# A change to a kernel

A Trainium2 kernel in raw Bass. Each change is traced through the code before it is run; then its result is given, and at the end why.

## The inputs

From the reference program:

~~~python
D_MODEL = 1024
BATCH = 1
SEQ = 256
DEPTH = 2
HEAD_DIM = 64
N_FOX = 6
N_DSA = 5
N_SB = 5
N_IDX_HEADS = 8
IDX_DIM = 64
TOPK_MAX = 256
N_MEM = 256
N_CA_HEADS = 4
CA_HEAD_DIM = 128
D_FF = 2816
ROPE_THETA = 10000.0
Q_BLOCK = 128
NORM_EPS = 1e-6
N_BRANCH = 3
HALF_STEP = 0.5
FGATE_BIAS_OFFSET = 3.0
FOX_W = N_FOX * HEAD_DIM
DSA_W = N_DSA * HEAD_DIM
SB_W = N_SB * HEAD_DIM
CA_W = N_CA_HEADS * CA_HEAD_DIM
IN_SPLITS = (3 * FOX_W, N_FOX, 3 * DSA_W, N_IDX_HEADS * IDX_DIM, IDX_DIM, N_IDX_HEADS, 3 * SB_W, N_BRANCH * D_MODEL)
D_IN = 3 * FOX_W + N_FOX + 3 * DSA_W + N_IDX_HEADS * IDX_DIM + IDX_DIM + N_IDX_HEADS + 3 * SB_W + N_BRANCH * D_MODEL
MIX_WIDTH = D_MODEL
SSD_HEADS = 8
SSD_HEAD_DIM = 64
SSD_INNER = SSD_HEADS * SSD_HEAD_DIM
SSD_GROUPS = 2
SSD_STATE = 128
SSD_CONV = 4
SSD_CHUNK = 256
SSD_XBC = SSD_INNER + 2 * SSD_GROUPS * SSD_STATE
SC_HEADS = 4
SC_HEAD_DIM = 64
SC_WIDTH = SC_HEADS * SC_HEAD_DIM
SC_CONV = 3
NSA_HEADS = 4
NSA_HEAD_DIM = 64
def setup_inputs(seed=0):
    out = dict(first_inputs(seed))
    for name, value in second_inputs(seed + 1).items():
        if name != "x":
            out[name + "_2"] = value
    return out
def setup_inputs(seed=0):
    import zlib
    import numpy as np
    out = dict(_drawn_inputs(seed))
    spreads = {}
    factors = {'ca_norm': 6.855,
     'mem_norm': 6.093,
     'ssd_d_2': 5.052,
     'ssd_norm_w_2': 3.205,
     'cmp_k_pos_2': 64.0,
     'cmp_v_pos_2': 28.475,
     'ffn_norm_w_2': 3.147,
     'ffn_conv_b_2': 3.199,
     'final_norm_w_2': 8.691,
     'ffn2_norm': 3.374}
    for name, (base, spread) in spreads.items():
        noise = np.random.default_rng([zlib.crc32(name.encode()), seed]).standard_normal(out[name].shape)
        drawn = base * np.exp(spread * noise) if base else spread * noise
        out[name] = jnp.asarray(drawn.astype(out[name].dtype))
    for name, factor in factors.items():
        out[name] = (out[name] * factor).astype(out[name].dtype)
    return out
~~~

## The kernel

This version passes the check below. Parts that the changes do not touch are left out, as marked.

~~~python
import numpy as np
import concourse.bass as bass
from concourse import mybir
from contextlib import ExitStack
F32 = mybir.dt.float32
I32 = mybir.dt.int32
ALU = mybir.AluOpType
ACT = mybir.ActivationFunctionType
AX = mybir.AxisListType
P = 128
D = 1024
S = 256
T = S // P
C = D // P
DEPTH = 2
HD = 64
N_FOX, N_DSA, N_SB, N_IDX = 6, 5, 5, 8
FOX_W, DSA_W, SB_W = N_FOX * HD, N_DSA * HD, N_SB * HD
CA_H, CA_W = 4, 512
# ... lines 20 to 27 left out
O_FQ, O_FK, O_FV = 0, FOX_W, 2 * FOX_W
# ... lines 29 to 38 left out
Z_Z, Z_X = 0, SSD_W
# ... lines 40 to 47 left out
N_CMP = (S - CMP_BLOCK) // CMP_STRIDE + 1
def constants():
    i = np.arange(P)
    inc = (i[:, None] <= i[None, :]).astype(np.float32)
    rot = np.zeros((P, P), np.float32)
# ... lines 53 to 94 left out
class Banks:
# ... lines 96 to 105 left out
    def released(self, name="dve_released"):
        return self.n.value(name) + sum(p == name for p in self.pending)
def build(nc, io, out, plan, found):
    const_at, _ = constants()
    n_const = sum(w for _, w in const_at.values())
    ctx = ExitStack()
    with ctx:
# ... lines 113 to 122 left out
        rope = sb("rope", [P, 2, 2, S])
# ... lines 124 to 134 left out
        a4 = sb("a4", [P, 4, S])
# ... lines 136 to 139 left out
        bank = [ctx.enter_context(nc.psum_tensor(f"bank{i}", [P, 512], F32)) for i in range(8)]
        def K(name, a=0, b=None):
            o, w = const_at[name]
            return consts[:, o + a:o + (w if b is None else b)]
# ... lines 144 to 170 left out
        hsT = cw(C, S)
# ... lines 172 to 176 left out
        V_F, V_FF, V_D = 0, FOX_W, FOX_W + N_FOX
# ... lines 178 to 180 left out
        oT = ca(C, S)
        xr = ca(2, S)
        ca = Carve(arena)
        cqT, ckT, cv, coT = ca(CA_H, S), ca(CA_H, S), ca(T, CA_W), ca(CA_H, S)
# ... lines 185 to 189 left out
        yT = ca(C, S)
        pcT = ca(NSA_H, S)
        xr2 = ca(2, S)
# ... lines 193 to 196 left out
        mT0 = g3[:, 0:C * S]
# ... lines 198 to 205 left out
        lf, lfn, lf2, lf3, cq = (cs_(T, 8) for _ in range(5))
# ... lines 207 to 211 left out
        sem = {name: ctx.enter_context(nc.semaphore(name)) for name in (
            [f"weights_in{r}" for r in range(RING)]
            + ["ident_in", "x_in0", "x_in1", "consts_in",
# ... lines 215 to 219 left out
               "proj_done",
# ... lines 221 to 230 left out
               "sums_ready",
               "mean_summed",
# ... lines 233 to 238 stand in the diff
               "mem_squared", "mem_rstd_done", "mem_scaled", "mem_ready", "memg_ready",
               "softplus_in", "softplus_out",
# ... lines 241 to 248 left out
        def seen(engine, kind):
            i = seen_at.get((engine, kind), 0)
            seen_at[engine, kind] = i + 1
            return bank[where[kind][i]]
        UP1 = ([("fq", i, O_FQ + P * i, P) for i in range(3)] + [("fk", i, O_FK + P * i, P) for i in range(3)]
# ... lines 254 to 259 left out
        ROPED = ("iq", "ik", "dq", "dk")
        TOK1 = [[(O_FV, 256, V_F)],
# ... lines 262 to 264 left out
        UP2 = ([("z", i, Z_Z + P * i, P) for i in range(4)] + [("xbc", i, Z_X + P * i, P) for i in range(8)]
               + [("sc", i, Z_SC + P * i, P) for i in range(6)] + [("nq", i, Z_Q + P * i, P) for i in range(2)]
               + [("kv", 0, Z_KC, P), ("ks", 0, Z_KS, -HD), ("kw", 0, Z_KW, -HD)])
# ... lines 268 to 276 left out
        def tile_parts(tiles):
            parts = []
            for j, (_, _, o, w) in enumerate(tiles):
                parts += [(j * P, o, -w), (j * P - w, o, -w)] if w < 0 else [(j * P, o, w)]
            return parts
        def tok_parts(cols):
            parts, a = [], 0
            for o, w, _ in cols:
                parts.append((a, o, w))
# ... lines 286 to 290 left out
        class Loader:
            def __init__(self, sp, n):
                self.sp, self.n, self.g, self.used = sp, n, 0, [None] * RING
            def slot(self, used_by):
                last = self.used.pop(0)
                self.used.append(used_by)
# ... lines 297 to 320 left out
            def ffn(self, w_gu, w_down, l, ff):
                for f in range(-(-ff // P)):
                    width = min(P, ff - f * P)
# ... lines 324 to 326 left out
        def _(sp):
# ... lines 328 to 330 left out
            xr_ = io["x"][0].rearrange("(t p) d -> p t d", p=P)
# ... lines 332 to 397 left out
        def _(pe):
            n = Counts()
            banks = Banks(n, where)
            slots = Slots(n)
            def free(kind, releaser="dve_released"):
                last = banks.oldest()
                if last:
                    pe.wait_ge(sem[last[0]], last[1])
                return bank[banks.take(kind, releaser)]
# ... lines 407 to 415 left out
            def tok(b, t, view, width, src):
                for c in range(C):
                    mm = pe.matmul(b[:, 0:width], src[:, c, t * P:(t + 1) * P], view[:, c, 0:width],
                                   start=(c == 0), stop=(c == C - 1))
# ... lines 420 to 435 left out
            def down(src, chunks, ready, last_rows=P):
# ... lines 437 to 449 left out
                for s in range(tail):
                    view = load(s)
                    for k in (2 * s, 2 * s + 1):
                        pe.wait_ge(*ready(k))
                        for m in range(C):
# ... lines 455 to 464 left out
            def ffn(ff, between=None, gated=True):
                n_f = -(-ff // P)
                base = banks.released("gu_ready")
                for f in range(n_f):
                    width = min(P, ff - f * P)
# ... lines 470 to 474 left out
                    for half in range(2):
                        b = free("up_done", "gu_ready" if gated and half else "dve_released")
                        up(b, view, half * P, width, xg if 2 * f < EARLY else hT, first=(f == 0 and half == 0))\
                            .then_inc(sem["up_done"], 1)
                        norm_step(2 * f + half)
                    if between:
                        between(f)
# ... lines 482 to 490 stand in the diff
                    pe.wait_ge(*loaded)
                    for j, (name, _, _, width) in enumerate(tiles):
                        w = P if width < 0 else width
                        k = 2 * i + j
                        if k == EARLY:
                            h_known()
# ... lines 497 to 516 stand in the diff
                pe.wait_ge(*loaded)
                for t in range(T):
                    b = free(kind, releaser)
                    tok(b, t, view, width, src).then_inc(sem[kind], 1)
            def gate_tiles(count):
                for _ in range(count // 2):
# ... lines 523 to 525 left out
                    for j in range(2):
                        b = free("gate_done", "act_released")
                        up(b, view, j * P, P, hT).then_inc(sem["gate_done"], 1)
            def turn(p, h_n):
                for h in range(h_n):
                    b = free("pt_done", "act_released")
# ... lines 532 to 534 left out
            def weigh(b, p0, v, pt, start=True, stop=True):
                pe.matmul(b[p0:p0 + HD, 0:S], v[0], pt[:, 0:S], start=start, stop=False, skip_group_check=True)
                return pe.matmul(b[p0:p0 + HD, P:S], v[1], pt[:, S:TRI], start=False, stop=stop, skip_group_check=True)
            def mem_turn(f):
                if f == 14:
                    pe.wait_ge(sem["mem_scaled"], n("mem_scaled"))
                    for k in range(4):
                        b = free("attn_done")
# ... lines 543 to 546 left out
                        mm.then_inc(sem["attn_done"], 1)
                if f in (16, 18):
                    l = (f - 16) // 2
                    pe.wait_ge(sem["rows2_in"], 16 * VEC2_DMAS * DEPTH)
                    b = free("attn_done")
                    for g in range(4):
                        mm = pe.transpose(b[:, g * P:(g + 1) * P], rows2[:, l, g, :], ident)
                    mm.then_inc(sem["attn_done"], 1)
            def attention1():
                pe.wait_ge(sem["dve_released"], banks.released())
                for h in range(N_SB):
                    b = free("attn_done")
# ... lines 559 to 561 left out
                      .then_inc(sem["attn_done"], 1)
                gate_tiles(6)
                pe.wait_ge(sem["operand_ready"], n("operand_ready"))
                for h in range(N_SB):
                    b = free("attn_done")
                    pe.matmul(b[:, 0:S], K("after"), LS[:, h, 0:S], start=True, stop=False, skip_group_check=True)
                    pe.matmul(b[:, P:S], ones, LS[:, h, S:TRI], start=False, stop=True, skip_group_check=True)
                    pe.matmul(b[:, S:TRI], K("after"), LS[:, h, S:TRI], start=True, stop=True)\
                      .then_inc(sem["attn_done"], 1)
                pe.wait_ge(sem["operand_ready"], n("operand_ready"))
                b = free("attn_done")
                pe.matmul(b[:, 0:8], incl, lf[:, 0, :], start=True, stop=True)
                pe.matmul(b[:, 8:16], ones, lf[:, 0, :], start=True, stop=False)
                pe.matmul(b[:, 8:16], incl, lf[:, 1, :], start=False, stop=True).then_inc(sem["attn_done"], 1)
                gate_tiles(4)
                pe.wait_ge(sem["operand_ready"], n("operand_ready"))
                for i in range(3):
                    b = free("attn_done")
                    for h in range(2 * i, min(2 * i + 2, N_SB)):
                        p0 = HD if h == 4 else HD * (h % 2)
                        v = [vtok[:, t, V_S + HD * h:V_S + HD * (h + 1)] for t in range(T)]
                        mm = weigh(b, p0, v, zS[:, h, :])
                    mm.then_inc(sem["attn_done"], 1)
# ... lines 585 to 597 left out
                        mm.then_inc(sem["attn_done"], 1)
# ... lines 599 to 605 left out
                        mm.then_inc(sem["attn_done"], 1)
# ... lines 607 to 609 left out
                pe.wait_ge(sem["act_released"], banks.released("act_released"))
# ... lines 611 to 615 left out
                    mm.then_inc(sem["attn_done"], 1)
# ... lines 617 to 623 left out
                        mm.then_inc(sem["attn_done"], 1)
# ... lines 625 to 627 left out
                pe.wait_ge(sem["act_released"], banks.released("act_released"))
# ... lines 629 to 633 left out
                    mm.then_inc(sem["attn_done"], 1)
                pe.wait_ge(sem["dve_released"], banks.released())
                for m in range(C):
                    if m % 2 == 0:
                        view, loaded = slots.next(10)
                        view = view.rearrange("p (m k n) -> p m k n", m=2, k=C)
                        pe.wait_ge(*loaded)
                    w = view[:, m % 2, :, :]
                    for own, tail in (((0, 1, 2), None), ((3, 4), 0), ((5, 6), HD)):
                        b = free("proj_done")
# ... lines 644 to 649 left out
                        mm.then_inc(sem["proj_done"], 1)
                merged = n.value("operand_ready")
                down(hsT, C, lambda k: (sem["operand_ready"], merged + k + 1))
                n("operand_ready", C)
            def memory():
                pe.wait_ge(sem["memg_ready"], n("memg_ready"))
                for j in range(2):
# ... lines 657 to 659 left out
                    for i in range(2):
                        b = free("proj_done")
                        up(b, view, i * P, P, memG).then_inc(sem["proj_done"], 1)
# ... lines 663 to 665 left out
                for j in range(2):
# ... lines 667 to 669 left out
                    for i in range(2):
                        b = free("proj_done")
                        up(b, view, i * P, P, hT).then_inc(sem["proj_done"], 1)
                pe.wait_ge(sem["dve_released"], banks.released())
                for t in range(T):
                    for i in range(2):
                        b = free("attn_done")
# ... lines 677 to 680 left out
                        mm.then_inc(sem["attn_done"], 1)
# ... lines 682 to 684 left out
                for h in range(CA_H):
                    b = free("pt_done", "act_released")
# ... lines 687 to 691 left out
                pe.wait_ge(sem["act_released"], banks.released("act_released"))
                for h in range(CA_H):
                    b = free("attn_done")
                    for k in range(T):
                        mm = pe.matmul(b[:, 0:S], cv[:, k, h * P:(h + 1) * P], cpT[:, h, k * S:(k + 1) * S],
                                       start=(k == 0), stop=(k == T - 1))
                    mm.then_inc(sem["attn_done"], 1)
# ... lines 699 to 705 stand in the diff
                for half in range(2):
                    view, loaded = slots.next(2)
                    view = view.rearrange("p (j n) -> p j n", n=P)
                    pe.wait_ge(*loaded)
                    for b, p0 in ((bk, 0), (bv, HD)):
                        for j in range(16):
                            mm = pe.matmul(b[:, 0:N_CMP], view[p0:p0 + HD, j, :],
                                           cmpX[p0:p0 + HD, 16 * half + j, :],
# ... lines 714 to 716 left out
                for t in range(T):
                    b = free("attn_done")
                    for i in range(4):
                        mm = pe.transpose(b[:, i * P:(i + 1) * P], xbc[:, i, t * P:(t + 1) * P], ident)
                    mm.then_inc(sem["attn_done"], 1)
                for g in range(2):
                    b = free("attn_done")
                    pe.matmul(b[:, 0:S], xbc[:, 4 + g, 0:P], xbc[:, 6 + g, :], start=True, stop=True)
                    pe.matmul(b[:, S:TRI], xbc[:, 4 + g, P:S], xbc[:, 6 + g, P:S], start=True, stop=True)\
                      .then_inc(sem["attn_done"], 1)
                b = free("attn_done")
                pe.matmul(b[:, 0:8], incl, lf[:, 0, :], start=True, stop=True)
                pe.matmul(b[:, 8:16], ones, lf[:, 0, :], start=True, stop=False)
                pe.matmul(b[:, 8:16], incl, lf[:, 1, :], start=False, stop=True).then_inc(sem["attn_done"], 1)
                for h in range(SSD_H):
                    b = free("attn_done")
                    pe.matmul(b[:, 0:S], lf[:, 0, h:h + 1].to_broadcast([P, P]), K("upto"), start=True, stop=False,
                              skip_group_check=True)
                    pe.matmul(b[:, P:S], lf[:, 1, h:h + 1].to_broadcast([P, P]), incl, start=False, stop=True,
                              skip_group_check=True).then_inc(sem["attn_done"], 1)
                pe.wait_ge(sem["operand_ready"], n("operand_ready"))
                b = free("attn_done")
                pe.matmul(b[:, 0:N_CMP], w2s[:, layer[0], 0:P], hid[:, 0, 0:N_CMP], start=True, stop=True)
                pe.matmul(b[0:N_CMP, 16:16 + HD], hid[:, 1, 0:N_CMP], w2s[:, layer[0], P:P + HD],
                          start=True, stop=True).then_inc(sem["attn_done"], 1)
                pe.wait_ge(sem["dve_released"], banks.released())
                for g in sharing(NSA_H):
                    b = free("attn_done")
# ... lines 745 to 749 left out
                    mm.then_inc(sem["attn_done"], 1)
                for t in range(T):
                    w = P * (t + 1)
                    for kT in (ksT, kwT):
                        for g in sharing(NSA_H):
                            b = free("attn_done")
# ... lines 756 to 758 left out
                            mm.then_inc(sem["attn_done"], 1)
                pe.wait_ge(sem["operand_ready"], n("operand_ready"))
                for i in range(SSD_H // 2):
                    b = free("attn_done")
# ... lines 763 to 765 left out
                    mm.then_inc(sem["attn_done"], 1)
                pe.wait_ge(sem["operand_ready"], n("operand_ready"))
                b = free("attn_done")
# ... lines 769 to 772 left out
                mm.then_inc(sem["attn_done"], 1)
                pe.wait_ge(sem["operand_ready"], n("operand_ready"))
                for t in range(T):
                    b = free("pt_done", "act_released")
# ... lines 777 to 780 left out
                pe.wait_ge(sem["act_released"], banks.released("act_released"))
                for i in range(NSA_H // 2):
                    b = free("attn_done")
                    for h in (2 * i, 2 * i + 1):
                        p0 = HD * (h % 2)
                        pe.matmul(b[p0:p0 + HD, 0:S], vcs[0:N_CMP, :], pcT[0:N_CMP, h, :], start=True, stop=False,
# ... lines 787 to 789 left out
                        weigh(b, p0, vs, npT[:, h, :], start=False, stop=False)
                        mm = weigh(b, p0, vw, npT[:, NSA_H + h, :], start=False, stop=True)
                    mm.then_inc(sem["attn_done"], 1)
                pe.wait_ge(sem["rstd_done"], n("rstd_done"))
                b = free("attn_done")
# ... lines 795 to 797 left out
                mm.then_inc(sem["attn_done"], 1)
                parts = n.value("operand_ready")
                down(yT, C, lambda k: (sem["operand_ready"], parts + 1))
# ... lines 801 to 804 left out
            b = free("attn_done")
            pe.transpose(b[:, 0:P], rows1[:, :], ident).then_inc(sem["attn_done"], 1)
# ... lines 807 to 811 left out
                        mm = pe.transpose(acc(m)[:, t * P:(t + 1) * P], x_in[:, t, m * P:(m + 1) * P], ident)
                mm.then_inc(sem["acc_done"], 1)
            for l in range(DEPTH):
# ... lines 815 to 821 stand in the diff
                memory()
                ffn(D_FF)
# ... lines 824 to 830 stand in the diff
                ffn(D_FF2, gated=False)
            for half in range(2):
                for k in range(2):
                    pe.wait_ge(sem["xg_ready"], n("xg_ready"))
                for t in range(T):
                    b = free("attn_done")
                    for j in range(4):
                        mm = pe.transpose(b[:, j * P:(j + 1) * P], xT[:, 4 * half + j, t * P:(t + 1) * P], ident)
                    mm.then_inc(sem["attn_done"], 1)
            norm_step(0)
        @block.scalar
        def _(act):
            n = Counts()
            def load(dst, src, name):
                act.dma_start(dst, src).then_inc(sem[name], 16)
# ... lines 846 to 855 left out
            def exps(*parts):
                act.wait_ge(sem["exp_in"], n("exp_in"))
                for v in parts:
                    ins = act.activation(v, v, ACT.Exp)
                ins.then_inc(sem["exp_out"], 1)
            def sigmoids(*parts):
                act.wait_ge(sem["sigmoid_in"], n("sigmoid_in"))
# ... lines 863 to 868 stand in the diff
                act.drain()
                act.activation(v, v, ACT.Exp, scale=-1.0)
                act.drain()
                act.activation(v, v, ACT.Ln, bias=1.0).then_inc(sem["softplus_out"], 1)
            def turned(dst, h_n, w):
                for h in range(h_n):
                    act.wait_ge(sem["pt_done"], n("pt_done"))
                    act.activation(dst[:, h, 0:w], seen("act", "pt_done")[:, 0:w], ACT.Copy)\
                       .then_inc(sem["act_released"], 1)
            def ffn1(between=None):
                for f in range(22):
                    j = f % 4
                    if 2 * f < EARLY:
                        act.wait_ge(sem["gate_ready"], n("gate_ready"))
                        act.activation(e4[:, j, :], a4[:, j, :], ACT.Sigmoid).then_inc(sem["gate_sigmoid"], 1)
# ... lines 884 to 893 left out
            def ffn2():
                for f in range(22):
                    w = min(P, D_FF2 - f * P)
                    act.wait_ge(sem["gate_ready"], n("gate_ready"))
                    act.activation(e4[0:w, f % 4, :], a4[0:w, f % 4, :], ACT.Sigmoid).then_inc(sem["gate_sigmoid"], 1)
# ... lines 899 to 942 left out
            for l in range(DEPTH):
                ffn1(start_work if l == 0 else None)
                if l == 0:
                    act.wait_ge(sem["sin_in"], n("sin_in"))
# ... lines 947 to 952 stand in the diff
                exps(zS[:, :, :])
                gate_tiles(6, 6)
                for t in range(T):
                    exps(sc[:, t, 0:N_FOX, 0:P * (t + 1)])
                gate_tiles(12, 6)
                turned(pT, N_FOX, TRI)
                gate_tiles(18, 2)
                for t in range(T):
# ... lines 961 to 966 stand in the diff
                    ins = act.activation(memG[:, c, :], memN[:, c, :], ACT.Copy, scale=gain("mem", l, c))
                ins.then_inc(sem["memg_ready"], 1)
                norm()
                for t in range(T):
                    exps(csc[:, t, :, :])
                for j in range(2):
                    for t in range(T):
                        act.wait_ge(sem["gate_done"], n("gate_done"))
                        act.activation(cv[:, t, 2 * P * j:2 * P * (j + 1)], seen("act", "gate_done")[:, 0:2 * P],
                                       ACT.Copy).then_inc(sem["act_released"], 1)
                turned(cpT, CA_H, T * S)
                norm()
                ffn1()
# ... lines 980 to 985 stand in the diff
                sigmoids((hidE[:, :, :], 2.0 * float(np.sqrt(2.0 / np.pi))))
                exps(mT[:, :, :])
# ... lines 988 to 990 left out
                for t in range(T):
                    act.wait_ge(sem["pt_done"], n("pt_done"))
                    act.activation(pcT[0:N_CMP, :, t * P:(t + 1) * P],
                                   seen("act", "pt_done")[0:N_CMP, :].rearrange("p (h q) -> p h q", q=P), ACT.Copy)\
# ... lines 995 to 1002 left out
        def _(pool):
            n = Counts()
            def power(dst, src, w, done="rstd_done"):
                pool.wait_ge(sem["ms_done"], n("ms_done"))
                pool.tensor_tensor(dst, src, nhalf[:, 0:1].to_broadcast([P, w]), ALU.pow).then_inc(sem[done], 1)
# ... lines 1008 to 1017 left out
            for _ in range(4 * DEPTH):
                power(rstd[:, :], ms[:, :], 2)
            power(rstd[:, :], ms[:, :], 2)
            for _ in range(3 * DEPTH):
                power(rstd[:, :], ms[:, :], 2)
        @block.vector
        def _(v):
# ... lines 1025 to 1029 left out
            def tt(out_, a, b, op):
                return v.tensor_tensor(out_, a, b, op)
# ... lines 1032 to 1037 left out
            def boundary(kind, gained, scale=1.0):
# ... lines 1039 to 1043 left out
                for k in range(4):
                    xs = xT[:, 2 * k:2 * k + 2, :]
                    b = bank[4 + k][:, :].rearrange("p (c s) -> p c s", s=S)
                    if kind == "norm":
                        ins = tt(xs, xg[:, 2 * k:2 * k + 2, :], spread(2), ALU.mult)
                    else:
                        v.wait_ge(sem["acc_done"], n("acc_done"))
                        if kind == "turned":
                            ins = v.tensor_copy(xs, b)
                        else:
                            ins = stt(xs, b, scale, xs, ALU.mult, ALU.add)
                    ins.then_inc(sem["x_ready"], 1)
# ... lines 1056 to 1115 left out
            def start_work(f):
# ... lines 1117 to 1119 left out
                if f == 9:
                    v.wait_ge(sem["mem_rstd_done"], n("mem_rstd_done"))
                    for t in range(T):
                        ins = ts(mem_rows[:, t, :], mem_rows[:, t, :], mem_rstd[:, t:t + 1], None, ALU.mult)
                    ins.then_inc(sem["mem_scaled"], 1)
                if f == 14:
                    for k in range(4):
                        v.wait_ge(sem["attn_done"], n("attn_done"))
                        ins = v.tensor_copy(memN[:, 2 * k:2 * k + 2, :],
                                            seen("dve", "attn_done")[:, :].rearrange("p (c s) -> p c s", s=S))
                        ins.then_inc(sem["dve_released"], 1)
                    v.drain().then_inc(sem["mem_ready"], 1)
                if f in (16, 18):
                    l, a = (f - 16) // 2, 0
                    v.wait_ge(sem["attn_done"], n("attn_done"))
                    b = seen("dve", "attn_done")
                    for g, k in enumerate((66, 88, 88, CMP_BLOCK)):
                        ins = v.tensor_copy(vecs2[:, l, a:a + k], b[:, g * P:g * P + k])
                        a += k
                    ins.then_inc(sem["dve_released"], 1)
                    v.drain()
            def ffn1(between=None):
                normed()
                for f in range(22):
                    j = f % 4
                    if 2 * f < EARLY:
                        v.wait_ge(sem["up_done"], n("up_done"))
                        tt(a4[:, j, :], seen("dve", "up_done")[:, 0:S], rbc[:, :], ALU.mult)\
                            .then_inc(sem["dve_released"], 1)
# ... lines 1149 to 1152 left out
                        tt(a4[:, j, :], a4[:, j, :], e4[:, j, :], ALU.mult)
                        v.drain()
                        tt(guT[:, f, :], a4[:, j, :], b4[:, j, :], ALU.mult).then_inc(sem["gu_ready"], 1)
                    else:
                        v.wait_ge(sem["gate_sigmoid"], n("gate_sigmoid"))
                        v.wait_ge(sem["up_done"], n("up_done", 2))
                        tt(a4[:, j, :], e4[:, j, :], seen("dve", "up_done")[:, 0:S], ALU.mult)\
                            .then_inc(sem["dve_released"], 1)
                        v.drain()
                        tt(guT[:, f, :], a4[:, j, :], seen("dve", "up_done")[:, 0:S], ALU.mult)\
# ... lines 1163 to 1167 left out
            def conv_ffn(dst, b, w, l, f, half):
# ... lines 1169 to 1171 left out
                ts(dst, b[0:w, 0:S], vec(2), vec(3), ALU.mult, ALU.add)
                v.drain()
                stt(dst[:, 1:S], b[0:w, 0:S - 1], vec(1), dst[:, 1:S], ALU.mult, ALU.add)
                v.drain()
                return stt(dst[:, 2:S], b[0:w, 0:S - 2], vec(0), dst[:, 2:S], ALU.mult, ALU.add)
            def ffn2(l):
                normed()
                for f in range(22):
                    j, w = f % 4, min(P, D_FF2 - f * P)
                    a_, b_ = a4[0:w, j, :], b4[0:w, j, :]
                    for half, dst in ((0, a_), (1, b_)):
                        v.wait_ge(sem["up_done"], n("up_done"))
                        b = seen("dve", "up_done")
                        if 2 * f < EARLY:
                            tt(topw[:, half, :], b[:, 0:S], rbc[:, :], ALU.mult).then_inc(sem["dve_released"], 1)
                            v.drain()
                            conv_ffn(dst, topw[:, half, :], w, l, f, half)
                        else:
                            conv_ffn(dst, b, w, l, f, half).then_inc(sem["dve_released"], 1)
                        if half == 0:
                            v.drain().then_inc(sem["gate_ready"], 1)
                    v.drain()
                    v.wait_ge(sem["gate_sigmoid"], n("gate_sigmoid"))
                    tt(a_, a_, e4[0:w, j, :], ALU.mult)
# ... lines 1196 to 1209 stand in the diff
                        v.drain()
                    v.wait_ge(sem["proj_done"], n("proj_done"))
                    b = seen("dve", "proj_done")
# ... lines 1213 to 1230 stand in the diff
                tt(p, p, m.unsqueeze(2).to_broadcast([P, h_n, w]), ALU.subtract).then_inc(sem["exp_in"], 1)
            def softmax_b(p, m, h_n, w):
                v.tensor_reduce(m, p, axis=AX.X, op=ALU.add)
# ... lines 1234 to 1237 left out
            def outputs(dst, count, last_rows=(0, P)):
                for i in range(count):
                    v.wait_ge(sem["attn_done"], n("attn_done"))
                    b = seen("dve", "attn_done")
                    p0, p1 = last_rows if i == count - 1 else (0, P)
                    d = dst(i)
                    v.tensor_copy(d[p0:p1, :], b[p0:p1, 0:S]).then_inc(sem["dve_released"], 1)
            def place1(name, i, w, b, early):
                dst = DEST1[name][0:w, i, :]
                scale = HD ** -0.5 if name in ("fq", "sq") else 1.0
                if early:
                    ins = stt(dst, b[0:w, 0:S], scale, rbc[0:w, :], ALU.mult, ALU.mult)
                else:
                    ins = ts(dst, b[0:w, 0:S], scale, None, ALU.mult)
                ins.then_inc(sem["dve_released"], 1)
            def mixer1(l):
                normed()
                proj(UP1, {k: DEST1[k] for k in ROPED}, place1, 0, xr)
                for cols in TOK1:
                    for t in range(T):
                        v.wait_ge(sem["proj_done"], n("proj_done"))
                        b = seen("dve", "proj_done")
                        a = 0
                        for _, w, c in cols:
                            ins = v.tensor_copy(vtok[:, t, c:c + w], b[:, a:a + w])
                            a += w
                        ins.then_inc(sem["dve_released"], 1)
                v.drain()
                for h in range(N_SB):
                    v.wait_ge(sem["attn_done"], n("attn_done"))
# ... lines 1268 to 1283 left out
                strict = K("strict_t").unsqueeze(1).to_broadcast([P, N_SB, TRI])
# ... lines 1285 to 1290 left out
                    v.wait_ge(sem["attn_done"], n("attn_done"))
                    tt(zS[:, h, :], seen("dve", "attn_done")[:, 0:TRI], lbS[:, h, :], ALU.add)\
                        .then_inc(sem["dve_released"], 1)
                v.drain().then_inc(sem["exp_in"], 1)
                v.wait_ge(sem["attn_done"], n("attn_done"))
                v.tensor_copy(cq[:, :, :], seen("dve", "attn_done")[:, 0:16].rearrange("p (t h) -> p t h", h=8))\
                 .then_inc(sem["dve_released"], 1)
# ... lines 1298 to 1300 left out
                for t in range(T):
                    w = P * (t + 1)
                    for g in sharing(N_FOX):
                        v.wait_ge(sem["attn_done"], n("attn_done"))
                        b = seen("dve", "attn_done")
                        for j, h in enumerate(g):
                            ins = stt(sc[:, t, h, 0:w], b[:, j * S:j * S + w], cq[:, t, h:h + 1],
                                      K("causal", P * (1 - t), 2 * P), ALU.add, ALU.add)
                        ins.then_inc(sem["dve_released"], 1)
# ... lines 1310 to 1314 left out
                        v.wait_ge(sem["attn_done"], n("attn_done"))
# ... lines 1316 to 1318 left out
                            .then_inc(sem["dve_released"], 1)
# ... lines 1320 to 1349 left out
                        v.wait_ge(sem["attn_done"], n("attn_done"))
# ... lines 1351 to 1354 left out
                            .then_inc(sem["dve_released"], 1)
# ... lines 1356 to 1369 left out
                for m in range(C):
                    for k in range(3):
                        v.wait_ge(sem["proj_done"], n("proj_done"))
                        tt(a4[:, k, :], gates[:, C * k + m, :], seen("dve", "proj_done")[:, 0:S], ALU.mult)\
                            .then_inc(sem["dve_released"], 1)
# ... lines 1375 to 1377 left out
                    tt(hsT[:, m, :], a4[:, 0, :], a4[:, 2, :], ALU.add).then_inc(sem["operand_ready"], 1)
                    v.drain()
            def memory():
                normed()
                for h in range(CA_H):
                    v.wait_ge(sem["proj_done"], n("proj_done"))
                    v.tensor_copy(ckT[:, h, :], seen("dve", "proj_done")[:, 0:S]).then_inc(sem["dve_released"], 1)
                for h in range(CA_H):
                    v.wait_ge(sem["proj_done"], n("proj_done"))
                    v.tensor_copy(cqT[:, h, :], seen("dve", "proj_done")[:, 0:S]).then_inc(sem["dve_released"], 1)
                for t in range(T):
                    for i in range(2):
                        v.wait_ge(sem["attn_done"], n("attn_done"))
                        ts(csc[:, t, 2 * i:2 * i + 2, :], seen("dve", "attn_done")[:, :].rearrange("p (h k) -> p h k", h=2),
                           P ** -0.5, None, ALU.mult).then_inc(sem["dve_released"], 1)
# ... lines 1393 to 1403 left out
            def place2(l):
                taps = lambda a: vecs2[:, l, a:a + 1]
                def place(name, i, w, b, early):
                    if name == "z":
                        tt(zT[:, i, :], b[:, 0:S], rbc[:, :], ALU.mult)
                        tt(zE[:, i, :], b[:, 0:S], rbc[:, :], ALU.mult).then_inc(sem["dve_released"], 1)
                    elif name == "xbc":
                        d = xbc[:, i, :]
                        ts(d, b[:, 0:S], taps(40 + i), taps(48 + i), ALU.mult, ALU.add)
                        for back in (1, 2, 3):
                            v.drain()
                            ins = stt(d[:, back:S], b[:, 0:S - back], taps(40 + i - 8 * back), d[:, back:S],
                                      ALU.mult, ALU.add)
                        ins.then_inc(sem["dve_released"], 1)
                    elif i < 4:
                        v.tensor_copy(scm[:, i, :], b[:, 0:S]).then_inc(sem["dve_released"], 1)
                    else:
                        tt(scm[:, i, :], b[:, 0:S], scm[:, i - 2, :], ALU.mult).then_inc(sem["dve_released"], 1)
                return place
            def mixer2(l):
# ... lines 1424 to 1426 left out
                for t in range(T):
                    v.wait_ge(sem["proj_done"], n("proj_done"))
                    v.tensor_copy(vtok2[:, t, :], seen("dve", "proj_done")[:, 0:148]).then_inc(sem["dve_released"], 1)
# ... lines 1430 to 1478 left out
                    v.wait_ge(sem["attn_done"], n("attn_done"))
                    tt(xdt[:, t, :].rearrange("p (h d) -> p h d", d=HD),
                       seen("dve", "attn_done")[:, :].rearrange("p (h d) -> p h d", d=HD),
                       lfn[:, t, :].unsqueeze(2).to_broadcast([P, SSD_H, HD]), ALU.mult).then_inc(sem["dve_released"], 1)
                for g in range(2):
                    v.wait_ge(sem["attn_done"], n("attn_done"))
                    v.tensor_copy(cbT[:, g, :], seen("dve", "attn_done")[:, 0:TRI]).then_inc(sem["dve_released"], 1)
                v.wait_ge(sem["attn_done"], n("attn_done"))
                v.tensor_copy(cq[:, :, :], seen("dve", "attn_done")[:, 0:16].rearrange("p (t h) -> p t h", h=8))\
                 .then_inc(sem["dve_released"], 1)
                v.drain()
                for h in range(SSD_H):
                    v.wait_ge(sem["attn_done"], n("attn_done"))
# ... lines 1492 to 1494 left out
                        .then_inc(sem["dve_released"], 1)
                v.drain().then_inc(sem["exp_in"], 1)
                v.wait_ge(sem["attn_done"], n("attn_done"))
                b = seen("dve", "attn_done")
                v.tensor_copy(kcT[:, 0:N_CMP], b[:, 0:N_CMP])
                v.tensor_copy(vcs[0:N_CMP, :], b[0:N_CMP, 16:16 + HD]).then_inc(sem["dve_released"], 1)
                for g in sharing(NSA_H):
                    v.wait_ge(sem["attn_done"], n("attn_done"))
                    b = seen("dve", "attn_done")[:, 0:NSA_H * 16].rearrange("p (t h n) -> p t h n", t=T, h=2)
                    for t in range(T):
                        ins = stt(cmpS[:, t, of(g), 0:N_CMP], b[:, t, :, 0:N_CMP], HD ** -0.5,
                                  K("cmpneg", 16 * t, 16 * t + N_CMP).unsqueeze(1).to_broadcast([P, 2, N_CMP]),
                                  ALU.mult, ALU.add)
                    ins.then_inc(sem["dve_released"], 1)
# ... lines 1509 to 1512 left out
                            v.wait_ge(sem["attn_done"], n("attn_done"))
# ... lines 1514 to 1516 left out
                                .then_inc(sem["dve_released"], 1)
# ... lines 1518 to 1530 left out
                    v.wait_ge(sem["attn_done"], n("attn_done"))
                    stt(yT[:, i, :], xbc[:, i, :], bcast[:, b0 + 16 + i:b0 + 17 + i], seen("dve", "attn_done")[:, 0:S],
                        ALU.mult, ALU.add).then_inc(sem["dve_released"], 1)
# ... lines 1534 to 1554 left out
                v.wait_ge(sem["attn_done"], n("attn_done"))
                ts(ms[:, :], seen("dve", "attn_done")[:, 0:T], 1.0 / SSD_W, EPS, ALU.mult, ALU.add)\
                    .then_inc(sem["dve_released"], 1)
# ... lines 1558 to 1573 left out
                v.wait_ge(sem["attn_done"], n("attn_done"))
# ... lines 1575 to 1580 left out
            v.wait_ge(sem["attn_done"], n("attn_done"))
# ... lines 1582 to 1610 left out
                    v.wait_ge(sem["attn_done"], n("attn_done"))
# ... lines 1612 to 1619 left out
def kernel(**inputs):
# ... lines 1621 to 1627 left out
    for _ in range(2):
        nc = _bacc.Bacc("TRN2", target_bir_lowering=False, num_devices=1)
        io = {k[3:]: nc.dram_tensor(k, a.shape, _mybir.dt.from_np(a.dtype), kind="ExternalInput").ap()
# ... lines 1631 to 1637 left out
~~~

## The check

Each version is built for the chip and then run in the instruction-level simulator with its race detector on. The run must end, and the outputs must be finite and agree with the reference within bounds. A version can fail by a data race, a semaphore race, a deadlock, NaN or inf, wrong values, a read of memory that it has not written, or a refusal by the build. The simulator fills memory that was never written with NaN and refuses most reads of bytes that still belong to an earlier tile. The race detector takes semaphore waits and drains, with what follows from them, as order. Queue order serves between TensorE's matmuls and transposes, except in the row-tile case below; on another engine it does not order a compute instruction's write after an earlier compute instruction's read, whatever the distance. It also counts as data races, when nothing orders them, two engines on one PSUM bank and 32-partition quadrant, reads included; two matmuls from different row tiles of one tiling mode into one bank and quadrant; and two Pool instructions in which different Q7 cores both read or both write the same 16 partitions, the cores being counted from each operand's start partition. A wait on an engine's compute instruction covers its earlier compute instructions. Most reads of SBUF or PSUM bytes last written under another tensor's name are refused, padding included.

## Change 1, to the kernel above

~~~diff
--- before.py
+++ after.py
@@ -233,6 +233,7 @@
                "ms_done",
                "rstd_done",
                "rstd_spread",
+               "halves_turned", "turned_used",
                "h_ready",
                "gate_sigmoid",
                "gate_ready",
@@ -482,9 +483,7 @@
                 down(guT, n_f, lambda k: (sem["gu_ready"], base + k + 1), ff - (n_f - 1) * P)
                 if not gated:
                     n("gu_ready", n_f)
-            def proj(tiles_all, roped):
-                late = []
-                tile = 0
+            def proj(tiles_all):
                 for i, tiles in enumerate(pairs(tiles_all)):
                     view, loaded = slots.next(len(tile_parts(tiles)))
                     view = view.rearrange("p (c n) -> p c n", n=S)
@@ -497,20 +496,6 @@
                         b = free("proj_done")
                         up(b, view, j * P, w, xg if k < EARLY else hT, first=(k == 0)).then_inc(sem["proj_done"], 1)
                         norm_step(k)
-                        copied = banks.released()
-                        while late:
-                            rotate(*late.pop(0))
-                        if name in roped:
-                            late.append((tile % 2, copied))
-                            tile += 1
-                while late:
-                    rotate(*late.pop(0))
-            def rotate(buf, copied):
-                pe.wait_ge(sem["dve_released"], copied)
-                b = free("attn_done")
-                pe.matmul(b[:, 0:S], K("rot"), rope_src[0][:, buf, :], start=True, stop=True)\
-                  .then_inc(sem["attn_done"], 1)
-            rope_src = [xr]
             def tokens(loads, width, src, kind="proj_done", releaser="dve_released"):
                 view, loaded = slots.next(loads)
                 view = view.rearrange("p (c n) -> p c n", n=S)
@@ -699,7 +684,7 @@
                 weighed = banks.released() - CA_H
                 down(coT, CA_H, lambda k: (sem["dve_released"], weighed + k + 1))
             def mixer2():
-                proj(UP2, ("nq", "kv", "ks", "kw"))
+                proj(UP2)
                 tokens(len(TOK2), 148, hT)
                 pe.wait_ge(sem["operand_ready"], n("operand_ready"))
                 bk, bv = free("cmp_tile"), free("cmp_tile")
@@ -815,7 +800,7 @@
                 ffn(D_FF, mem_turn if l == 0 else None)
                 if l == 0:
                     pe.wait_ge(sem["consts_in"], 16)
-                proj(UP1, ROPED)
+                proj(UP1)
                 for cols in TOK1:
                     tokens(len(cols), sum(w for _, w, _ in cols), hT)
                 attention1()
@@ -824,7 +809,6 @@
             n("xg_ready", 4)
             norm_step(0)
             norm_step(1)
-            rope_src[0] = xr2
             for l in range(DEPTH):
                 layer[0] = l
                 mixer2()
@@ -863,6 +847,22 @@
                 for v, s in parts:
                     ins = act.activation(v, v, ACT.Sigmoid, scale=s)
                 ins.then_inc(sem["sigmoid_out"], 1)
+            def turn_halves(tiles_all, roped, xr_):
+                tile = 0
+                for name, _, _, width in tiles_all:
+                    done = n("proj_done")
+                    b = seen("act", "proj_done")
+                    if name in roped:
+                        w = HD if name == "kv" else P if width < 0 else width
+                        act.wait_ge(sem["proj_done"], done)
+                        if tile >= 2:
+                            act.wait_ge(sem["turned_used"], n("turned_used"))
+                        for p0 in range(0, w, HD):
+                            act.activation(xr_[p0:p0 + 32, tile % 2, :], b[p0 + 32:p0 + HD, 0:S], ACT.Copy, scale=-1.0)
+                            ins = act.activation(xr_[p0 + 32:p0 + HD, tile % 2, :], b[p0:p0 + 32, 0:S], ACT.Copy)
+                        ins.then_inc(sem["halves_turned"], 1)
+                        tile += 1
+                n("turned_used", 2)
             def softplus(v, src):
                 act.wait_ge(sem["softplus_in"], n("softplus_in"))
                 act.activation(v, src, ACT.Abs)
@@ -947,6 +947,10 @@
                     act.activation(rope[:, :, :, :].rearrange("p a b c -> p (a b c)"),
                                    arena[:, 0:4 * S], ACT.Sin).then_inc(sem["sin_out"], 1)
                 norm()
+                turn_halves(UP1, ROPED, xr)
+                n("proj_done", T * len(TOK1))
+                for _ in range(T * len(TOK1)):
+                    seen("act", "proj_done")
                 softplus(lS[:, :, :], zS[:, :, :])
                 softplus(lf3[:, :, :], lf3[:, :, :])
                 gate_tiles(0, 6)
@@ -961,6 +965,9 @@
                     exps(sc[:, t, 0:N_DSA, 0:P * (t + 1)])
                 gate_tiles(20, 4)
                 turned(pT, N_DSA, TRI)
+                n("proj_done", 3 * C + 2 * CA_H)
+                for _ in range(3 * C + 2 * CA_H):
+                    seen("act", "proj_done")
                 if l == 0:
                     act.wait_ge(sem["mem_ready"], n("mem_ready"))
                 for c in range(C):
@@ -980,6 +987,10 @@
                 norm()
             norm()
             for l in range(DEPTH):
+                turn_halves(UP2, ("nq", "kv", "ks", "kw"), xr2)
+                n("proj_done", T)
+                for _ in range(T):
+                    seen("act", "proj_done")
                 sigmoids((mT0[:, :], 1.0), (zE[:, :, :], 1.0), (g12[:, :, :], 1.0))
                 softplus(lf3[:, :, :], lf3[:, :, :])
                 exps(anegs[:, :])
@@ -1196,14 +1207,7 @@
                     v.drain()
                     tt(guT[0:w, f, :], a_, b_, ALU.mult).then_inc(sem["gu_ready"], 1)
             def proj(tiles_all, roped, place, blk, xr_):
-                late, tile = [], 0
-                def combine(dst, buf, w):
-                    v.wait_ge(sem["attn_done"], n("attn_done"))
-                    tt(a4[0:w, 0, :], xr_[0:w, buf, :], rope[0:w, blk, 0, :], ALU.mult)
-                    tt(a4[0:w, 1, :], seen("dve", "attn_done")[0:w, 0:S], rope[0:w, blk, 1, :], ALU.mult)
-                    v.drain()
-                    tt(dst, a4[0:w, 0, :], a4[0:w, 1, :], ALU.add).then_inc(sem["dve_released"], 1)
-                    v.drain()
+                tile = 0
                 for k, (name, i, _, width) in enumerate(tiles_all):
                     w = P if width < 0 else width
                     if name == "sc" and i >= 4:
@@ -1213,18 +1217,18 @@
                     if name in roped:
                         if name == "kv":
                             v.tensor_copy(kvT[HD:P, 0, :], b[HD:P, 0:S])
-                        v.tensor_copy(xr_[0:w, tile % 2, :], b[0:w, 0:S]).then_inc(sem["dve_released"], 1)
+                            w = HD
+                        tt(a4[0:w, 0, :], b[0:w, 0:S], rope[0:w, blk, 0, :], ALU.mult)
+                        v.wait_ge(sem["halves_turned"], n("halves_turned"))
+                        v.drain().then_inc(sem["dve_released"], 1)
+                        tt(a4[0:w, 1, :], xr_[0:w, tile % 2, :], rope[0:w, blk, 1, :], ALU.mult)\
+                            .then_inc(sem["turned_used"], 1)
+                        v.drain()
+                        tt(roped[name][0:w, i, :], a4[0:w, 0, :], a4[0:w, 1, :], ALU.add)
+                        v.drain()
+                        tile += 1
                     else:
                         place(name, i, w, b, k < EARLY)
-                    while late:
-                        combine(*late.pop(0))
-                    if name in roped:
-                        if name == "kv":
-                            w = HD
-                        late.append((roped[name][0:w, i, :], tile % 2, w))
-                        tile += 1
-                while late:
-                    combine(*late.pop(0))
             def softmax_a(p, m, h_n, w):
                 v.tensor_reduce(m, p, axis=AX.X, op=ALU.max)
                 v.drain()
~~~

### Trace

1. The hunks, in order.
- Semaphore list: adds `halves_turned` and `turned_used`.
- TensorE `proj`: loses the `roped` argument, `late` and `tile`.
- TensorE `proj` body: removes `rotate`, with its wait on `dve_released`, its `free("attn_done")` bank and its `attn_done` increment.
- TensorE `mixer2` and layer loop: call `proj(UP2)` and `proj(UP1)`; `rope_src[0] = xr2` goes.
- ScalarE: new `turn_halves` reads the `proj_done` bank `b` in 32-partition pieces, writes `xr_[:, tile % 2, :]`, waits on `proj_done` and `turned_used`, increments `halves_turned`.
- ScalarE first loop: calls it for `UP1` and skips `T * len(TOK1)` and `3 * C + 2 * CA_H` values of `proj_done`.
- ScalarE second loop: calls it for `UP2` and skips `T`.
- VectorE `proj`: `combine` goes, with its `attn_done` wait. A roped tile now multiplies `b` by `rope[.., 0, :]`, waits on `halves_turned`, releases the bank, multiplies `xr_` by `rope[.., 1, :]` and adds.

2. Are ScalarE's new operands legal? For `w = 128`, `p0` takes 0 and 64. The four copies are `xr_[0:32]` from `b[32:64]`, `xr_[32:64]` from `b[0:32]`, `xr_[64:96]` from `b[96:128]` and `xr_[96:128]` from `b[64:96]`. Each has 32 partitions, starts at a multiple of 32, reads fp32 from PSUM and writes SBUF. The Trainium skill, "PSUM — Partial Sum Buffer", lists ScalarE as a reader of PSUM. Whether an activation's output may start in another quadrant than its input, the Trainium skill does not say, so a refusal by the build stays possible and unproven.

3. Do the counts of `proj_done` on ScalarE follow TensorE? Per layer of the first loop TensorE increments once per `UP1` tile, then `T` times per entry of `TOK1`, then three times for each `m` in `attention1` (3 × 8 = 24), then 2 × 2 for `memG` and 2 × 2 for `hT` in `memory` (8). ScalarE counts one per `UP1` tile, `T * len(TOK1)`, and `3 * C + 2 * CA_H` = 32, which equals 24 + 8. The value tokens of `memory` are read by ScalarE under `gate_done`, so they are not in this count. In the second loop TensorE gives 23 tiles of `UP2` (4 + 8 + 6 + 2 + 3) and `T` = 2 from `tokens`; ScalarE counts 23 and 2. `Counts` is left out, so `n(name, k)` is read from its use in `n("operand_ready", C)` as an advance by k. On that reading the counts and the `seen("act", "proj_done")` indices agree.

4. Does the removal of `rotate` unbalance `attn_done` or `dve_released`? Before, a roped tile took two banks, gave one `attn_done` increment and two `dve_released` increments. After, it takes one bank, no `attn_done`, and one release from `v.drain().then_inc(sem["dve_released"], 1)`. Both the increment in `rotate` and the wait in `combine` go together. The removed `pe.wait_ge(sem["dve_released"], copied)` ordered TensorE's read of `xr`, a read that no longer exists.

5. The handshake on `xr_`, run for the four roped tiles of `UP2` (`nq` 0, `nq` 1, `kv`, `ks`, `kw` make five). The list has two `nq` tiles, so the count is five, tiles 0 to 4. With base value u of `turned_used`: tiles 0 and 1 do not wait; tile 2 waits for u+1, given by VectorE's read of `xr_[:, 0, :]` for tile 0; tile 3 waits for u+2; tile 4 waits for u+3, the read of buffer 0 for tile 2. `n("turned_used", 2)` then brings ScalarE's count to u+5, matching VectorE's five increments. VectorE's read of `xr_` for tile j follows `v.wait_ge(sem["halves_turned"], n("halves_turned"))` at value j+1 above base, incremented by ScalarE's last copy, which covers its earlier ones. For `kv` both sides use `w = HD`, so rows 0 to 63 are written and read. No cycle forms: ScalarE's tile j needs TensorE's tile j and VectorE's tile j−2, both earlier.

6. Is the bank released too early? The release is a drain after VectorE's own read of `b` and after the wait on `halves_turned`. TensorE's `free` waits on that release before reusing the bank, so both readers are finished before the next matmul writes it.

7. Are ScalarE's and VectorE's reads of the same bank ordered against each other? Take the first roped tile of `UP1` in layer 0, with `proj_done` value k+1.
- TensorE: `up(...).then_inc(sem["proj_done"], 1)` raises the semaphore to k+1.
- ScalarE: `act.wait_ge(sem["proj_done"], done)` with `done` = k+1, no `turned_used` wait since `tile` = 0, then `act.activation(xr_[0:32, 0, :], b[32:64, 0:S], ...)` and the other pieces.
- VectorE: `v.wait_ge(sem["proj_done"], n("proj_done"))` at k+1, then at once `tt(a4[0:w, 0, :], b[0:w, 0:S], rope[0:w, blk, 0, :], ALU.mult)`.
- Both take `bank[where["proj_done"][i]]` with the same index i, by step 3.
- VectorE's wait on `halves_turned` stands on the line after its read of `b`, so it does not put that read after ScalarE's.
- ScalarE waits on nothing that VectorE increments after this read: `turned_used` for tile j comes from tile j−2, and tiles 0 and 1 skip it.
The two reads cover columns 0 to 255 of one bank in quadrants 0 and 1 at least, and 2 and 3 when `w` = 128. The Trainium skill, "PSUM — Partial Sum Buffer", states that a ScalarE read with a VectorE read on one bank and quadrant raises the collision error, and the check counts it as a data race, reads included. The pair is unordered on every schedule, at every roped tile. For `kv`, `v.tensor_copy(kvT[HD:P, 0, :], b[HD:P, 0:S])` uses quadrants 2 and 3, which ScalarE avoids, but the multiply on rows 0 to 63 still meets it.

8. Remaining places. `a4[.., 0]` and `a4[.., 1]` are written, drained, read by the add and drained again, so the next tile's writes are ordered. `xr` lies in the arena; ScalarE's first write of it per call follows a `proj_done` wait, and the carve-up and earlier users of those bytes are left out, so this is not decided. The sign convention must equal `K("rot")`, whose values are left out. Early tiles (`k < EARLY`) in `UP1` begin with `fq` and `fk`, and roped tiles got no `rbc` factor before or after.

9. Weighing. The build should accept the kernel unless the partition-shifted activations of step 2 are refused, which no printed line shows. Counts balance, so deadlock and semaphore races are not expected. The unordered ScalarE and VectorE reads of the `proj_done` bank in step 7 are certain and are met at the first roped tile of layer 0, before any value comparison. The run is expected to fail with a data race, a PSUM bank conflict.

Verdict before the run: it fails with a data race (chance of passing: 3 in 100).

### Result

The version failed with a data race.

~~~text
PsumBankConflict: PSUM bank conflict (core 0): Activation READ(bank1) and the earlier DVE READ(bank1) both use PSUM bank 1, partitions 32-63, and nothing orders them: the earlier instruction is DVE instruction #146 and engine Activation is only synchronized with DVE instructions through #142.
Prior Instruction I-9693 : DVE TensorTensor wait:S[proj_done]>=7 out=[dt.float32@a4_set:[[1024, 128], [1, 256]]] in=[dt.float32@bank1_set:[[512, 128], [1, 256]], dt.float32@rope_set:[[1024, 128], [1, 256]]] op=AluOpType.mult 
Current Instruction I-8526 : ACT Activation wait:S[proj_done]>=7 out=[dt.float32@arena_set+10012:[[11100, 32], [1, 256]]] in=[dt.float32@bank1_set+16384:[[512, 32], [1, 256]], 0, -1, 0] func=ActivationFunctionType.Copy 
~~~

## Trying a fix

Step 7 found it: Activation I-8526 and the DVE multiply I-9693, both after `proj_done` >= 7, read bank 1, partitions 32-63, unordered. The repair must move VectorE's `halves_turned` wait ahead of its reads of `b`; the later release then still covers both readers.

~~~diff
--- before.py
+++ after.py
@@ -1216,9 +1216,9 @@
                     b = seen("dve", "proj_done")
                     if name in roped:
+                        v.wait_ge(sem["halves_turned"], n("halves_turned"))
                         if name == "kv":
                             v.tensor_copy(kvT[HD:P, 0, :], b[HD:P, 0:S])
                             w = HD
                         tt(a4[0:w, 0, :], b[0:w, 0:S], rope[0:w, blk, 0, :], ALU.mult)
-                        v.wait_ge(sem["halves_turned"], n("halves_turned"))
                         v.drain().then_inc(sem["dve_released"], 1)
                         tt(a4[0:w, 1, :], xr_[0:w, tile % 2, :], rope[0:w, blk, 1, :], ALU.mult)\
~~~

Every VectorE read of a roped bank now follows ScalarE's last copy from it, for `UP1` and `UP2`. Counts stay the same. ScalarE needs only `turned_used` from two tiles back, so no waiting cycle arises. The token releases still cover the final adds for TensorE. The remaining risk lies in left-out parts: the sign in `K("rot")` and earlier users of the bytes of `xr` and `xr2`. A pass is likely. Chance of passing: 83 in 100.

The patched version passed the check.

The patched version passed: the PSUM conflict is cured and the counts held, though it was not run on a chip. "The repair must move VectorE's `halves_turned` wait" is too strong: making ScalarE wait for VectorE's read would also order the pair. VectorE's multiply no longer overlaps ScalarE's copies. The `kv` `tensor_copy`, in quadrants 2 and 3, is ordered more than needed. `proj` serves both lists, so no second place needs mending.

## Why change 1 failed

The deciding rule: two engines may not use one PSUM bank and 32-partition quadrant unordered, reads included. The check applies it, and the Trainium skill, "PSUM — Partial Sum Buffer", states it. Before the change, VectorE alone read the tiles of `proj` from their banks.

A chip could go wrong too, where the reads overlap in time: that page reports the collision error and wrong read data; this kernel was not run on a chip.

The trace in hindsight. Step 7 decided it and holds.

Step 5's opening is false: "the four roped tiles of `UP2`". There are five (two `nq`, `kv`, `ks`, `kw`), as the step itself then corrects.

The result settles the open doubts. The build accepted the partition-shifted copies of step 2. The patched version keeps the ScalarE code and passes, so the `proj_done` counts of step 3, the reuse of `xr` and the sign convention of step 8 hold in the simulator.

Step 3 rested on the left-out `Counts`, and step 8 on the left-out arena layout and `K("rot")`.

To carry over. When a change lets a second engine read the same PSUM tile, check that the two engines' accesses to each bank and quadrant they share are ordered, by a wait of one on the other or by a chain of waits through a third engine. A shared wait on the matmul's semaphore orders neither reader against the other.
